# A change to a kernel

A Trainium2 kernel in raw Bass. Each change is traced through the code before it is run; then its result is given, and at the end why.

## The inputs

From the reference program:

~~~python
D_MODEL = 1024
BATCH = 1
SEQ = 128
DEPTH = 1
DEC_BATCH = 1
DEC_SEQ = 512
PAST_LEN = 128
GRID_W = 64
ROPE_BASE = 10000.0
RET_HEADS = 4
RET_DK = 128
RET_DV = 256
RET_CHUNK = 128
DIFF_HEADS = 8
DIFF_DH = 64
Q_BLOCK = 128
FFN_HIDDEN = -(-8 * D_MODEL // (3 * 256)) * 256
RET_QK_W = RET_HEADS * RET_DK
RET_V_W = RET_HEADS * RET_DV
DIFF_QK_W = DIFF_HEADS * 2 * DIFF_DH
DIFF_V_W = DIFF_HEADS * 2 * DIFF_DH
W_IN_COLS = 2 * RET_QK_W + 2 * RET_V_W + 2 * DIFF_QK_W + DIFF_V_W + 2 * D_MODEL
RMS_EPS = 1e-6
GN_EPS = 1e-5
kernel_name = "hybrid_retention_diffattn_dit_step"
~~~

The reference program's inputs, by name, type and shape:

~~~text
x_prompt: float32 [1, 128, 1024]
x_sample: float32 [1, 512, 1024]
state_ret_fwd: float32 [1, 1, 4, 128, 256]
state_ret_bwd: float32 [1, 1, 4, 128, 256]
cache_diff_k: float32 [1, 1, 128, 8, 2, 64]
cache_diff_v: float32 [1, 1, 128, 8, 128]
c: float32 [1, 1024]
c_ctx: float32 [1024]
norm1_g: float32 [1, 1024]
norm2_g: float32 [1, 1024]
w_ada: float32 [1, 1024, 6144]
b_ada: float32 [1, 6144]
w_in: float32 [1, 1024, 8192]
b_gate: float32 [1, 2048]
ret_decay_fwd: float32 [1, 4]
ret_decay_bwd: float32 [1, 4]
ret_gn_g: float32 [1, 1024]
w_ret_out: float32 [1, 1024, 1024]
diff_lambda_q1: float32 [1, 64]
diff_lambda_k1: float32 [1, 64]
diff_lambda_q2: float32 [1, 64]
diff_lambda_k2: float32 [1, 64]
diff_subln_g: float32 [1, 128]
w_diff_out: float32 [1, 1024, 1024]
w_o: float32 [1, 1024, 1024]
w_ffn_gate: float32 [1, 1024, 2816]
w_ffn_up: float32 [1, 1024, 2816]
w_ffn_down: float32 [1, 2816, 1024]
final_norm_g: float32 [1024]
~~~

## The kernel

This version passes the check below. Parts that the changes do not touch are left out, as marked.

~~~python
from contextlib import ExitStack
import numpy as np
import concourse.bass as bass
from concourse import mybir
F32 = mybir.dt.float32
F32R = mybir.dt.float32r
ACT = mybir.ActivationFunctionType
ALU = mybir.AluOpType
AX = mybir.AxisListType
P = 128
D = 1024
KT = D // P
LAT_TILES = 4
TILES = 5
LAT = LAT_TILES * P
TOK = TILES * P
HALF = TOK // 2
UC = 256
BANK = 512
RH = 4
RDV = 256
DH = 8
DHD = 64
# ... lines 24 to 31 left out
PHASES = [("qk_r", 4, "act", "act"), ("v_r", 4, "act", "act"), ("g_r", 4, "act", "act"),
          ("gate_r", 4, "act", "act"), ("gate_d", 4, "act", "act"), ("ret_out", 4, "dve", "dve"),
          ("q_d", 4, "act", "act"), ("k_d", 4, "act", "act"), ("v_d", 4, "act", "act"),
# ... lines 35 to 37 left out
def lay_out_phases():
    first, count, reader, before, start = {}, {}, {}, {}, {}
    unit, total = 0, {"act": 2, "dve": 2}
    last = [("act", 2), ("dve", 2)]
    for name, n, *readers in PHASES:
        first[name], count[name], reader[name] = unit, n, readers
        before[name] = list(last)
        start[name] = dict(total)
        same = readers[0] == readers[1]
        for s in range(2):
            last[s] = (readers[s], total[readers[s]] + (2 * n - 2 + 2 * s if same else n))
        for e in set(readers):
            total[e] += 2 * n if same else n
        unit += n
    return first, count, reader, before, start
FIRST, COUNT, READER, BEFORE, START = lay_out_phases()
ADA_FIRST = {"gate_r": 0, "gate_d": 4, "ret_out": 8, "v_d": 12}
AHEAD = 1
# ... lines 56 to 63 stand in the diff
    if r[0] == r[1]:
        return i * 4 + (START[name][r[0]] + 2 * par + j + 1)
    return i * 2 + (START[name][r[par]] + j + 1)
def unit_of(name, i, par):
# ... lines 68 to 75 stand in the diff
        ctx.enter_context(nc.sbuf_tensor("arena", [P, arena_bytes // 4], F32))
        origin = nc.sbuf_base - arena_bytes
        def at(name, kb, shape, dt=F32):
            return nc.alloc_sbuf_tensor_at(name, shape, dt, offset=origin + int(kb * KB))
        def small(name, shape, dt=F32):
            return ctx.enter_context(nc.sbuf_tensor(name, shape, dt))
        def sem(name):
            return ctx.enter_context(nc.semaphore(name))
        H, W, A, B, Y, M, S = 0, 40, 88, 128, 148, 168, 188
        h_hi = at("h_hi", H, [P, KT, TOK], F32R)
        h_lo = at("h_lo", H + 20, [P, KT, TOK], F32R)
        mod_rows = at("mod_rows", H + 24, [2, 2 * D])
# ... lines 88 to 94 stand in the diff
        mix_lo = at("mix_lo", H + 20, [P, KT, TOK], F32R)
        h2_hi = at("h2_hi", H, [P, KT, TOK], F32R)
        h2_lo = at("h2_lo", H + 20, [P, KT, TOK], F32R)
        w_raw = [at(f"w_raw{s}", W + 8 * s, [P, KT, UC]) for s in range(2)]
        w_hi = [at(f"w_hi{s}", W + 16 + 8 * s, [P, KT, UC], F32R) for s in range(2)]
        w_lo = [at(f"w_lo{s}", W + 32 + 8 * s, [P, KT, UC], F32R) for s in range(2)]
        x_nat = at("x_nat", A, [P, TILES, D])
# ... lines 102 to 106 left out
        lam_in = at("lam_in", A + 31, [P, 4, DHD])
        lam_mul = at("lam_mul", A + 32, [P, 2, DHD])
        qk_r = at("qk_r", A, [P, 2 * RH, TOK])
        v_r = at("v_r", A + 20, [P, TILES, D])
        yg_hi = at("yg_hi", A, [P, KT, TOK], F32R)
        yg_lo = at("yg_lo", A + 20, [P, KT, TOK], F32R)
        qk_d = at("qk_d", A, [P, 2 * DH, TOK])
        od_hi = at("od_hi", A, [P, KT, TOK], F32R)
        od_lo = at("od_lo", A + 20, [P, KT, TOK], F32R)
        hid_hi = at("hid_hi", A, [P, KT, TOK], F32R)
        hid_lo = at("hid_lo", A + 20, [P, KT, TOK], F32R)
        rope = at("rope", B, [P, 2, LAT])
        swapped = at("swapped", B + 4, [P, 2, LAT])
        rope_tmp = at("rope_tmp", B + 8, [P, 2, LAT])
        g_r = at("g_r", B, [P, TILES, D])
        v_d = at("v_d", B, [P, TILES, D])
        gate_row = at("gate_row", B, [P, 4, D])
        fin_g = at("fin_g", B + 16, [P, D])
        ada_a = [at(f"ada_a{s}", Y + 8 * s if s < 5 else H + 8 * (s - 5), [P, KT, UC]) for s in range(8)]
        y_nat = at("y_nat", Y, [P, TILES, D])
        gate_d = at("gate_d", Y, [P, KT, TOK])
        x1 = at("x1", Y, [P, TILES, D])
        k_fb = at("k_fb", M, [P, 2, TILES, P])
        q_fb = at("q_fb", M + 5, [P, 2, LAT_TILES, P])
        state = at("state", M + 9, [P, 2, LAT_TILES, RDV])
        s_ends = at("s_ends", M + 17, [P, 2, RDV])
        mixT = at("mixT", M, [P, KT, TOK])
        diag_r = at("diag_r", M, [P, TILES, P])
        silu_g = at("silu_g", M, [P, 2, TOK])
        hid_f = at("hid_f", M + 5, [P, 2, TOK])
        gated = at("gated", M + 10, [P, 4, UC])
        junk2 = at("junk2", M + 16, [P, D])
        kc_T = at("kc_T", S, [P, DH, P])
        decay = at("decay", S + 4, [P, RH, P])
        w_q = at("w_q", S + 6, [P, 2, RH, P])
        v_cache = at("v_cache", S + 4, [P, D])
        hf = at("hf", S + 10, [P, 3, TOK])
        ada_b = [at(f"ada_b{s}", S + 4 + 4 * s, [P, KT // 2, UC]) for s in range(2)]
        ada_acc = at("ada_acc", S + 12, [P, 2, 2, UC])
        k_head = at("k_head", S + 10, [P, TOK])
# ... lines 147 to 149 left out
        junk_o = at("junk_o", S + 8, [P, P])
        aT = at("aT", S + 10, [P, 3, TILES, P])
        ident = small("ident", [P, P])
        cols = small("cols", [P, ROWS])
        mod = small("mod", [P, 48, 2])
        silu_c = small("silu_c", [P, KT, 2])
        sc = small("sc", [P, KT, 2])
        stats = small("stats", [P, 40])
        rstd = small("rstd", [P, 40])
        pos_col = small("pos_col", [P, 2])
        w_k = small("w_k", [P, 2, RH])
# ... lines 161 to 167 stand in the diff
        ones_col = small("ones_col", [P, 1])
        mean_var = stats[:, :].rearrange("p (n c) -> p n c", c=2)
# ... lines 170 to 175 stand in the diff
            return x.rearrange("p (b c) -> p b c", b=2)
        def one_tile(x, n):
            return x[:, bass.ds(n, 1), :].rearrange("p a (b c) -> p (a b) c", b=2)
        w_landed = [sem(f"w_landed{s}") for s in range(2)]
        w_hi_done, w_lo_done = sem("w_hi_done"), sem("w_lo_done")
        mm_done = sem("mm_done")
        freed = {"act": sem("freed_act"), "dve": sem("freed_dve")}
        ld_ident, ld_rows, ld_x, ld_kc = sem("ld_ident"), sem("ld_rows"), sem("ld_x"), sem("ld_kc")
        ld_tab, ld_rope, ld_scal, ld_vc = sem("ld_tab"), sem("ld_rope"), sem("ld_scal"), sem("ld_vc")
        ld_x1, ld_fin = sem("ld_x1"), sem("ld_fin")
        ada_a_in = [sem(f"ada_a_in{s}") for s in range(8)]
        ada_b_in = [sem(f"ada_b_in{s}") for s in range(2)]
        r_ctx_out, vd_stored, k_stored, stored = sem("r_ctx_out"), sem("vd_stored"), sem("k_stored"), sem("stored")
        rows_T = sem("rows_T")
        cols_ready = sem("cols_ready")
        kc_ps, kc_done = sem("kc_ps"), sem("kc_done")
        setup_a, setup_v = sem("setup_a"), sem("setup_v")
        dve_step = sem("dve_step")
        sub_ready = sem("sub_ready")
        ada_row_ps, ada_row, ada_cols = sem("ada_row_ps"), sem("ada_row"), sem("ada_cols")
        ada_pre = sem("ada_pre")
        ada_step = sem("ada_step")
        norm = {n: {q: sem(f"{n}_{q}") for q in ("sums", "mean", "root", "scaled")}
                for n in ("norm1", "normy", "normo", "norm2", "normf")}
        n2t = {n: {q: sem(f"{n}_{q}") for q in ("ps", "f", "f2", "hi", "lo", "scale")} for n in ("h", "yg", "od", "h2")}
        rope_in, rope_mul = sem("rope_in"), sem("rope_mul")
        rope_done = sem("rope_done")
        r_k, r_kT, r_kfb, r_s, r_dec = sem("r_k"), sem("r_kT"), sem("r_kfb"), sem("r_s"), sem("r_dec")
        r_q, r_s0, r_kv, r_ends, r_state = sem("r_q"), sem("r_s0"), sem("r_kv"), sem("r_ends"), sem("r_state")
# ... lines 205 to 213 stand in the diff
        hid_h, hid_l = sem("hid_h"), sem("hid_l")
        y_done = sem("y_done")
        def act_split(act, unit, s):
            act.wait_ge(w_landed[s], (unit - s) * 8 + 16)
            act.wait_ge(mm_done, unit * 2 - 2 + AHEAD)
            act.activation(w_hi[s][:, :, :], w_raw[s][:, :, :], ACT.Copy).then_inc(w_hi_done, 1)
        def dve_split(dve, unit, s):
# ... lines 221 to 223 left out
        def pe_wait_unit(pe, name, i, par):
            r, val = BEFORE[name][par]
            pe.wait_ge(freed[r], val)
# ... lines 227 to 229 left out
        def sums_over_partitions(pe, slot, out):
            for m in range(2):
                for c in range(2):
                    last = pe.matmul(out[:, 2 * m + c:2 * m + c + 1], ada_acc[:, slot, c, m * P:(m + 1) * P],
                                     ones_col[:, :], start=True, stop=True)
            return last
        def pe_ada_sums(pe, name, i, par):
            pe.wait_ge(ada_step, i * 32 + (16 * (ADA_FIRST[name] + par) + 32))
            return sums_over_partitions(pe, par, bank(4 * par + 3, 4, HALF))
        def pe_T_unit(pe, name, i, par, hi, lo, split=None):
            for j in range(2):
                cs = slice(j * P, (j + 1) * P)
                for k in range(KT):
                    if split and par == 0 and j == 0:
                        pe.wait_ge(split[0], split[1] + k + 1)
                    for n, (w, x) in enumerate(((w_lo[par], hi), (w_hi[par], lo), (w_hi[par], hi))):
                        for h in range(2):
                            last = pe.matmul(bank(4 * par + 2 * j + h, HALF), w[:, k, cs],
# ... lines 248 to 252 left out
        def pe_N_unit(pe, name, i, par, hi, lo, kt=KT, split=None):
            for t in range(TILES):
                ts = slice(t * P, (t + 1) * P)
# ... lines 256 to 270 left out
        def pe_to_T(pe, which, src, diagonals=None):
# ... lines 272 to 290 left out
        def act_to_T_shifted(act, which, hi, shift):
            q = n2t[which]
            def modulate(k):
# ... lines 294 to 296 left out
                out, x, scale, bias = modulated(which, shift, k, 1, slice(LAT, TOK))
                act.activation(out, x, ACT.Identity, scale=scale, bias=bias).then_inc(q["f"], 1)
            act.wait_ge(q["scale"], 1)
            modulate(0)
            for k in range(KT):
# ... lines 302 to 305 left out
                act.activation(hi[:, k, :], hf[:, k % 3, :], ACT.Copy).then_inc(q["hi"], 1)
        def dve_to_T_shifted(dve, which, hi, lo, shift):
            q = n2t[which]
            dve.wait_ge(q["scale"], 1)
            for k in range(KT + 2):
                if k < KT:
# ... lines 312 to 314 left out
                    out, x, scale, bias = modulated(which, shift, k, 0, slice(0, LAT))
                    dve.tensor_scalar(out, x, scale, bias, ALU.mult, ALU.add).then_inc(q["f2"], 1)
# ... lines 317 to 320 left out
        def act_to_T(act, which, hi, scale):
            q = n2t[which]
            for k in range(KT):
                act.wait_ge(q["ps"], k + 1)
                act.activation(hi[:, k, :], in_pair(k), ACT.Copy, scale=scale(k)).then_inc(q["hi"], 1)
        def dve_to_T(dve, which, hi, lo, scale):
            q = n2t[which]
            for k in range(KT):
                dve.wait_ge(q["hi"], k + 1)
                dve.scalar_tensor_tensor(lo[:, k, :], in_pair(k), scale(k), hi[:, k, :].bitcast(F32),
                                         ALU.mult, ALU.subtract).then_inc(q["lo"], 1)
# ... lines 332 to 344 left out
        def _(sp):
# ... lines 346 to 348 left out
            sp.dma_start(x_nat[:, 0:LAT_TILES, :], a["x_sample"][0].rearrange("(t p) c -> p t c", p=P)).then_inc(ld_x, 16)
            sp.dma_start(x_nat[:, LAT_TILES, :], a["x_prompt"][0]).then_inc(ld_x, 16)
# ... lines 351 to 392 left out
            sp.wait_ge(k_stored, 16)
            sp.wait_ge(r_ctx_out, RH * 32)
        @block.gpsimd
        def _(pool):
            pool.dma_start(ident[:, :], a["const_ident"]).then_inc(ld_ident, 16)
# ... lines 398 to 412 left out
            def swap_halves(name, qk, size, first, tile0, i, par):
                pool.wait_ge(freed["act"], freed_after(name, i, par, 1))
                pool.wait_ge(rope_done, i * 2 + (first + par + AHEAD))
                tile = i * 4 + (tile0 + 2 * par)
                for r in range(0, P, size):
                    f = r + size if (r // size) % 2 == 0 else r - size
                    pool.dma_start(swapped[r:r + size, :, :], qk[f:f + size, bass.ds(tile, 2), 0:LAT]).then_inc(rope_in, 16)
            with pool.Fori(0, 2) as i:
# ... lines 421 to 424 left out
            def load_ends(h):
                for n, src in enumerate(("state_ret_fwd", "state_ret_bwd")):
                    pool.dma_start(s_ends[:, n, :], a[src][0, 0, bass.ds(h, 1)].rearrange("h k v -> k (h v)")).then_inc(r_s0, 16)
            def weigh_queries(h):
                q = qk_r[:, bass.ds(h, 1), 0:LAT].rearrange("p a (c i) -> p (a c) i", i=P)
                for n in range(2):
                    w = w_q[:, n, bass.ds(h, 1), :].to_broadcast([P, LAT_TILES, P])
                    pool.tensor_tensor(q_fb[:, n, :, :], q, w, ALU.mult).then_inc(r_q, 1)
            def place_ends():
                for n, c in enumerate((0, LAT_TILES - 1)):
# ... lines 435 to 439 left out
            with pool.Fori(0, RH - 1) as h:
# ... lines 441 to 448 left out
            for name in ("gate_r", "gate_d", "ret_out"):
                with pool.Fori(0, 2) as i:
# ... lines 451 to 454 left out
            load_ada("v_d", 0, 0)
            for name, first, tile0 in (("q_d", 4, 0), ("k_d", 8, DH)):
                with pool.Fori(0, 2) as i:
                    for par in range(2):
                        swap_halves(name, qk_d, P // 4, first, tile0, i, par)
            for i, par in ((0, 1), (1, 0), (1, 1)):
                load_ada("v_d", i, par)
            pool.wait_ge(ada_step, 16 * 17)
# ... lines 463 to 483 stand in the diff
                pool.tensor_tensor(diag[:, n, :, :], ident[:, :].unsqueeze(1).to_broadcast([P, 4, P]),
                                  mod[:, m:m + 4, (n // 2) % 2:(n // 2) % 2 + 1].to_broadcast([P, 4, P]), ALU.mult).then_inc(gb_diag, 1)
            pool.wait_ge(mix_sum, KT)
            pool.dma_start(x1[:, 0:LAT_TILES, :], a["x_sample"][0].rearrange("(t p) c -> p t c", p=P)).then_inc(ld_x1, 16)
            pool.dma_start(x1[:, LAT_TILES, :], a["x_prompt"][0]).then_inc(ld_x1, 16)
            pool.dma_start(fin_g[:, :], a["final_norm_g"].partition_broadcast(P)).then_inc(ld_fin, 16)
        @block.tensor
        def _(pe):
            pe.wait_ge(ld_ident, 16)
            pe.wait_ge(ld_rows, 8 * 16)
            pe.transpose(bank(6, ROWS), rows[0:ROWS, :], ident[0:ROWS, 0:ROWS]).then_inc(rows_T, 1)
            pe.wait_ge(ld_kc, 16)
            for h in range(DH):
                last = pe.transpose(bank(4 + h // 4, P, (h % 4) * P), k_cache[:, h * P:(h + 1) * P], ident[:, :])
# ... lines 498 to 500 left out
            def mod_columns(group, start, stop):
                pe.wait_ge(ada_row, group)
                for m in range(start, stop):
                    last = pe.transpose(bank(7, 2, 2 * m), mod_rows[0:2, m * P:(m + 1) * P], ident[0:2, 0:2])
                last.then_inc(ada_cols, 1)
            pe.wait_ge(freed["act"], 2)
            for n in range(6):
                if n == 5:
                    mod_columns(1, 0, 8)
                    pe.wait_ge(ada_pre, 32)
                    for m in range(2):
                        sums_over_partitions(pe, m, bank(7, 4, 2 * (12 + 2 * m)))
                pe.wait_ge(ada_a_in[n], 16)
                for k in range(KT):
                    last = pe.matmul(psum[0:2, n * UC:(n + 1) * UC], silu_c[:, k, :], ada_a[n][:, k, :],
# ... lines 516 to 536 left out
            def states_and_outputs(h, next_too):
# ... lines 538 to 540 left out
                for s in range(4):
# ... lines 542 to 544 left out
                    pe.matmul(bank(4 + s % 2, RDV), k_fb[:, 0, f, :], v_chunk(f), start=True, stop=True)
                    pe.matmul(bank(4 + s % 2, RDV, RDV), k_fb[:, 1, b, :], v_chunk(b), start=True, stop=True).then_inc(r_kv, 1)
# ... lines 547 to 550 left out
                for p_, c in enumerate(OUT_ORDER):
                    pe.wait_ge(r_y, h * TILES + (AHEAD + max(0, p_ - 1)))
                    out = bank(6 + p_ % 2, RDV)
                    if c < LAT_TILES:
                        pe.wait_ge(r_state, h * 3 + (2 if c in (1, 2) else 3))
                        if c in (0, LAT_TILES - 1):
# ... lines 557 to 559 left out
                    pe.matmul(out, s_dec[:, c, :], v_chunk(c), start=(c == LAT_TILES), stop=True).then_inc(r_out, 1)
# ... lines 561 to 563 left out
            with pe.Fori(0, RH - 1) as h:
# ... lines 565 to 575 left out
            pe_dense(pe, "q_d", pe_T_unit, h_hi, h_lo)
            pe_dense(pe, "k_d", pe_T_unit, h_hi, h_lo)
            pe_dense(pe, "v_d", pe_N_unit, h_hi, h_lo)
            pe.wait_ge(freed["act"], START["diff_out"]["act"])
            pe.wait_ge(rope_done, 12 + AHEAD)
            for h in range(DH):
                last = pe.transpose(bank(6 + h // 4, P, (h % 4) * P), qk_d[:, DH + h, LAT:TOK], ident[:, :])
# ... lines 583 to 645 stand in the diff
                pe.matmul(bank(n), ones[:, :], diag[:, n, :, :].rearrange("p a b -> p (a b)"),
                          start=True, stop=True).then_inc(gb_ps, 1)
            pe.wait_ge(norm["normo"]["scaled"], TILES)
            pe.wait_ge(gb_row, 8)
            pe_to_T(pe, "od", o_nat)
            pe_dense(pe, "diff_out", pe_T_unit, od_hi, od_lo, split=(n2t["od"]["lo"], 0))
            pe_dense(pe, "w_o", pe_N_unit, mix_hi, mix_lo, split=(mix_l, 0))
# ... lines 653 to 662 left out
        def _(act):
            load_rows(act, packed[4:])
            primes = iter(range(16))
            def set_table(func, **kw):
                n = next(primes)
                return act.activation(prime[:, n:n + 1], ident[:, 0:1], func, **kw)
            act.wait_ge(rows_T, 1)
            act.activation(cols[:, :], bank(6, ROWS), ACT.Copy).then_inc(cols_ready, 1)
            for n, row in enumerate((ROW_C, ROW_CCTX)):
                act.activation(silu_c[:, :, n], bank(6, KT, row), ACT.Silu).then_inc(freed["act"], 1)
            def sums(which, src, waste):
                for t in range(TILES):
                    if t:
                        act.wait_ge(norm[which]["sums"], t)
                    act.activation(waste[:, :], src[:, t, :], ACT.Square, accum_out=stats[:, t:t + 1]).then_inc(norm[which]["sums"], 1)
            def block_sums(which, done0):
                def evacuate(i, par):
                    for t in range(TILES):
                        if t in (0, LAT_TILES):
                            act.wait_ge(x1_done, i * 4 + (done0 + 2 * par + (1 if t == 0 else 2) + AHEAD))
                        act.wait_ge(norm[which]["sums"], i * (2 * TILES) + (par * TILES + t + AHEAD))
                        act.activation(junk2[:, 0:UC], x1[:, t, bass.ds(i * (2 * UC) + par * UC, UC)], ACT.Square,
                                       accum_out=stats[:, bass.ds(i * 2 + (t * 4 + par), 1)]).then_inc(norm[which]["sums"], 1)
# ... lines 686 to 693 left out
            act.activation(kc_T[:, :, :].rearrange("p a b -> p (a b)"), psum[:, 4 * BANK:6 * BANK], ACT.Copy).then_inc(kc_done, 1)
            act.wait_ge(setup_v, 1)
            act.activation(w_k[:, :, :], gam_c[:, :, :], ACT.Exp, scale=-1.0).then_inc(setup_a, 1)
            act.wait_ge(setup_v, 2)
            act.activation(stats[:, 8:16], gam_c[:, :, :].rearrange("p a b -> p (a b)"), ACT.Ln).then_inc(setup_a, 1)
            act.wait_ge(setup_v, 4)
            act.activation(lamv[:, 0:2], lamv[:, 0:2], ACT.Exp).then_inc(setup_a, 1)
            act.activation(gam_c[:, :, :], lg[:, :, :], ACT.Exp, scale=float(P)).then_inc(setup_a, 1)
            act.wait_ge(setup_v, 6)
            act.activation(w_k[:, :, :], w_k[:, :, :], ACT.Exp).then_inc(setup_a, 1)
            act.activation(decay[:, :, :], decay[:, :, :], ACT.Exp).then_inc(setup_a, 1)
            for n in range(2):
                for h in range(RH):
                    act.activation(w_q[:, n, h, :], row_pos[:, n, :], ACT.Exp, scale=lg[:, n, h:h + 1]).then_inc(setup_a, 1)
            def evacuate_rows(u, v):
                act.wait_ge(ada_row_ps, v)
                act.activation(mod_rows[:, u * UC:v * UC], psum[0:2, u * UC:v * UC], ACT.Copy).then_inc(ada_row, 1)
            evacuate_rows(0, 4)
            act.wait_ge(w_landed[0], 16)
            act.activation(w_hi[0][:, :, :], w_raw[0][:, :, :], ACT.Copy).then_inc(w_hi_done, 1)
# ... lines 714 to 729 left out
            def copy_T(name, dst, tile0, scale):
                def evacuate(i, par):
                    for j in range(2):
                        act.wait_ge(mm_done, ready(name, i, par, j))
                        act.activation(one_tile(dst, i * 4 + (tile0 + 2 * par + j)), T_tile(4 * par + 2 * j), ACT.Copy,
                                       scale=scale).then_inc(freed["act"], 1)
                return evacuate
            def copy_N(name, dst, func, after=0):
                def evacuate(i, par):
# ... lines 739 to 748 left out
                    act.activation(dst[:, LAT_TILES, bass.ds(cs, UC)], bank(4 * par + 2, UC), func).then_inc(freed["act"], 1)
# ... lines 750 to 754 left out
            def copy_keys(h):
                act.activation(k_head[:, :], qk_r[:, bass.ds(h + RH, 1), :].rearrange("p a i -> p (a i)"), ACT.Copy).then_inc(r_k, 1)
            def weigh_keys(h):
                act.wait_ge(r_kT, h + 1)
                for n in range(2):
                    act.activation(k_fb[:, n, :, :].rearrange("p a b -> p (a b)"), psum[:, 0:TOK], ACT.Copy,
                                   scale=w_k[:, n, bass.ds(h, 1)]).then_inc(r_kfb, 1)
            def store_and_evacuate(h, next_too):
# ... lines 763 to 766 left out
                act.activation(kv_ctx[:, :], bank(5), ACT.Copy).then_inc(r_ctx, 1)
# ... lines 768 to 773 left out
                for p_, c in enumerate(OUT_ORDER):
                    act.wait_ge(r_out, h * TILES + (p_ + 1))
                    act.activation(y_nat[:, c, bass.ds(h * RDV, RDV)], bank(6 + p_ % 2, RDV), ACT.Copy).then_inc(r_y, 1)
                act.wait_ge(r_ctx_out, h * 32 + 32)
            set_table(ACT.Copy).then_inc(r_y, AHEAD)
# ... lines 779 to 781 left out
            with act.Fori(0, RH - 1) as h:
# ... lines 783 to 786 left out
            def normalize_head(h):
                for t in range(TILES):
                    n, y = h * TILES + t, y_nat[:, t, bass.ds(h * RDV, RDV)]
                    act.activation(y, y, ACT.Identity, scale=rstd[:, bass.ds(n, 1)],
                                   bias=rstd[:, bass.ds(n + RH * TILES, 1)]).then_inc(y_norm, 1)
            def gate(name, dst, col0):
                def evacuate(i, par):
                    if name == "gate_r":
                        normalize_head(i * 2 + par)
                    for j in range(2):
# ... lines 797 to 800 left out
                        act.activation(one_tile(dst, tile), T_tile(4 * par + 2 * j), ACT.Sigmoid,
                                       bias=cols[:, bass.ds(tile + (ROW_BGATE + col0), 1)]).then_inc(freed["act"], 1)
                return evacuate
            set_table(ACT.Sigmoid)
            dense("gate_r", gate("gate_r", mixT, 0))
            act_to_T(act, "yg", yg_hi, gn_gain)
            dense("gate_d", gate("gate_d", gate_d, KT))
            dense("ret_out", lambda i, par: None)
            dense("q_d", copy_T("q_d", qk_d, 0, DHD ** -0.5))
            dense("k_d", copy_T("k_d", qk_d, DH, 1.0))
# ... lines 811 to 865 stand in the diff
                act.wait_ge(gb_ps, n + 1)
                act.activation(gate_row[:, n // 2, (n % 2) * BANK:(n % 2 + 1) * BANK], bank(n), ACT.Copy).then_inc(gb_row, 1)
            act.wait_ge(sub_ready, 1)
            act_to_T(act, "od", od_hi, subln_gain)
            def mix_hi_part(i, par):
                for j in range(2):
                    act.wait_ge(mix_sum, i * 4 + (2 * par + j + 1))
                    tile = i * 4 + (2 * par + j)
                    act.activation(one_tile(mix_hi, tile), one_tile(mixT, tile), ACT.Copy).then_inc(mix_h, 1)
            dense("diff_out", mix_hi_part)
            set_table(ACT.Copy).then_inc(norm["norm2"]["sums"], AHEAD)
# ... lines 877 to 880 left out
            def up(third):
                name = f"up{third}"
                def evacuate(i, par):
                    for j in range(2):
# ... lines 885 to 888 left out
                        else:
                            act.wait_ge(freed["dve"], freed_after(name, i, 1, j))
                            tile = i * 2 + j
                            act.activation(hid_hi[:, bass.ds(tile, 1), :].rearrange("p a b -> p (a b)"),
                                           hid_f[:, j, :], ACT.Copy).then_inc(hid_h, 1)
                return evacuate
            set_table(ACT.Silu)
            for third in range(3):
                dense(f"up{third}", up(third))
                if third == 2:
                    set_table(ACT.Copy).then_inc(norm["normf"]["sums"], AHEAD)
# ... lines 900 to 902 left out
        def _(dve):
# ... lines 904 to 921 left out
            def mean(which, n, scale, eps, first=0):
                dve.tensor_scalar(rstd[:, 0:n], stats[:, first:first + n], scale, eps, ALU.mult, ALU.add).then_inc(norm[which]["mean"], 1)
# ... lines 924 to 937 left out
            for t in range(TILES):
                dve.tensor_scalar(x_nat[:, t, :], x_nat[:, t, :], rstd[:, t:t + 1], None, ALU.mult).then_inc(norm["norm1"]["scaled"], 1)
            y, u, t0, t1, log1p = flat(w_k), flat(gam_c), stats[:, 16:24], stats[:, 24:32], stats[:, 8:16]
            dve.wait_ge(setup_a, 1)
            dve.tensor_scalar(u, y, 1.0, None, ALU.add).then_inc(setup_v, 1)
# ... lines 943 to 966 left out
            dve.tensor_scalar(w_k[:, :, :], w_k[:, :, :], P ** -0.5, None, ALU.mult).then_inc(setup_v, 1)
            dve.tensor_scalar(decay[:, :, :], decay[:, :, :], P ** -0.5, None, ALU.mult).then_inc(setup_v, 1)
# ... lines 969 to 981 left out
            dve.tensor_scalar(sub_gain[:, :], cols[:, ROW_SUBLN:ROW_SUBLN + 1], 1.0 - LAM_INIT, None, ALU.mult).then_inc(sub_ready, 1)
            def scales(which, m, gain):
                dve.wait_ge(dve_step, steps[0])
                (dve.scalar_tensor_tensor(sc[:, :, :], mod[:, m:m + KT, :], 1.0,
                                              cols[:, gain:gain + KT].unsqueeze(2).to_broadcast([P, KT, 2]), ALU.add, ALU.mult)
                 .then_inc(n2t[which]["scale"], 1))
# ... lines 988 to 1011 left out
            def rotate(name, qk, first, tile0, swaps, before):
                def evacuate(i, par):
                    x = qk[:, bass.ds(i * 4 + (tile0 + 2 * par), 2), 0:LAT]
                    dve.wait_ge(freed["act"], freed_after(name, i, par, 1))
                    dve.wait_ge(rope_done, i * 2 + (first + par + AHEAD))
                    dve.tensor_tensor(rope_tmp[:, :, :], x, rope[:, 0:1, :].to_broadcast([P, 2, LAT]), ALU.mult).then_inc(rope_mul, 1)
                    dve.wait_ge(rope_in, i * (32 * swaps) + (before + 16 * swaps * (par + 1)))
                    dve.tensor_tensor(swapped[:, :, :], swapped[:, :, :], rope[:, 1:2, :].to_broadcast([P, 2, LAT]), ALU.mult).then_inc(rope_mul, 1)
                    dve.wait_ge(rope_mul, i * 4 + (2 * (first + par) + 2))
                    dve.tensor_tensor(x, rope_tmp[:, :, :], swapped[:, :, :], ALU.add).then_inc(rope_done, 1)
# ... lines 1022 to 1027 left out
            with dve.Fori(0, RH) as h:
                dve.wait_ge(r_s0, h * 32 + 32)
                for s in range(3):
# ... lines 1031 to 1033 left out
                    for n, (c_to, c_from) in enumerate(((s + 1, s), (2 - s, 3 - s))):
                        last = dve.scalar_tensor_tensor(state[:, n, c_to, :], state[:, n, c_from, :] if s else s_ends[:, n, :],
                                                        gam_c[:, n, bass.ds(h, 1)], bank(4 + s % 2, RDV, n * RDV), ALU.mult, ALU.add)
                    last.then_inc(r_state, 1)
                    if s == 1:
                        dve.wait_ge(r_s, h + 1)
                        dve.tensor_tensor(s_dec[:, :, :], psum[:, 2 * BANK:2 * BANK + TOK].rearrange("p (c i) -> p c i", i=P),
                                          decay[:, bass.ds(h, 1), :].to_broadcast([P, TILES, P]), ALU.mult).then_inc(r_dec, 1)
# ... lines 1042 to 1051 left out
            dve.tensor_scalar(rstd[:, 0:n], mean_var[:, :, 1], GN_EPS, None, ALU.add).then_inc(norm["normy"]["mean"], 1)
            inverse("normy", n)
            dve.scalar_tensor_tensor(rstd[:, n:2 * n], mean_var[:, :, 0], -1.0, rstd[:, 0:n], ALU.mult, ALU.mult).then_inc(norm["normy"]["scaled"], 1)
            def gate_head(i, par):
                hs = bass.ds((i * 2 + par) * RDV, RDV)
                dve.wait_ge(y_norm, (i * 2 + par) * TILES + TILES)
                dve.tensor_tensor(y_nat[:, :, hs], y_nat[:, :, hs], g_r[:, :, hs], ALU.mult).then_inc(y_gated, 1)
# ... lines 1059 to 1062 left out
            def gated_ret(i, par):
                for j in range(2):
                    dve.wait_ge(mm_done, ready("ret_out", i, par, j))
                    if j == 1:
                        dve.tensor_copy(mod[:, bass.ds(i * 4 + (GATE1 + 2 * (ADA_FIRST["ret_out"] + par)), 2), :],
                                        bank(4 * par + 3, 4, HALF).rearrange("p (m s) -> p m s", s=2))
                    x = one_tile(mixT, i * 4 + (2 * par + j))
                    dve.tensor_tensor(x, T_tile(4 * par + 2 * j), x, ALU.mult).then_inc(freed["dve"], 1)
            dense("ret_out", gated_ret)
            ada_partial("v_d", 0, 0)
            dve.wait_ge(ld_rope, 32)
            dense("q_d", rotate("q_d", qk_d, 4, 0, 4, 128))
            dense("k_d", rotate("k_d", qk_d, 8, DH, 4, 128 + 256))
            dense("v_d", nothing, peel=1)
            dve.wait_ge(freed["act"], START["diff_out"]["act"])
            dve.wait_ge(freed["dve"], START["diff_out"]["dve"])
# ... lines 1079 to 1126 stand in the diff
            for t in range(TILES):
                x = o_nat[:, t, :].rearrange("p (h e) -> p h e", e=P)
                dve.tensor_tensor(x, x, r[:, :, t:t + 1].to_broadcast([P, DH, P]), ALU.mult).then_inc(norm["normo"]["scaled"], 1)
            dve_to_T(dve, "od", od_hi, od_lo, subln_gain)
            def mixed(i, par):
                for j in range(2):
                    tile = i * 4 + (2 * par + j)
                    g, x = one_tile(gate_d, tile), one_tile(mixT, tile)
                    dve.wait_ge(mm_done, ready("diff_out", i, par, j))
                    dve.tensor_tensor(g, T_tile(4 * par + 2 * j), g, ALU.mult).then_inc(freed["dve"], 1)
                    dve.wait_ge(freed["dve"], freed_after("diff_out", i, par, j))
                    dve.tensor_tensor(x, x, g, ALU.add).then_inc(mix_sum, 1)
# ... lines 1139 to 1144 left out
            def residual(name, g, done0):
                def evacuate(i, par):
                    cs = bass.ds(i * (2 * UC) + par * UC, UC)
                    for j in range(2):
                        dve.wait_ge(mm_done, ready(name, i, par, j))
                        nt = LAT_TILES if j == 0 else 1
                        src = bank(4 * par + 2 * j, nt * UC).rearrange("p (t c) -> p t c", c=UC) if j else \
                            psum[:, 4 * par * BANK:(4 * par + 2) * BANK].rearrange("p (t c) -> p t c", c=UC)
                        row = gate_row[:, 2 * g + j:2 * g + j + 1, cs].to_broadcast([P, nt, UC])
                        x = x1[:, 0:LAT_TILES, cs] if j == 0 else x1[:, LAT_TILES:TILES, cs]
                        dve.wait_ge(x1_done, i * 4 + (done0 + 2 * par + j + AHEAD))
                        dve.tensor_tensor(gated[:, 0:nt, :], src, row, ALU.mult).then_inc(freed["dve"], 1)
                        dve.wait_ge(freed["dve"], freed_after(name, i, par, j))
                        dve.tensor_tensor(x, x, gated[:, 0:nt, :], ALU.add).then_inc(x1_done, 1)
# ... lines 1159 to 1162 left out
            mean("norm2", TILES, 1.0 / D, RMS_EPS, first=20)
            inverse("norm2", TILES)
            for t in range(TILES):
                dve.tensor_scalar(diag_r[:, t, :], ident[:, :], rstd[:, t:t + 1], None, ALU.mult).then_inc(norm["norm2"]["scaled"], 1)
            dve_to_T_shifted(dve, "h2", h2_hi, h2_lo, SHIFT2)
            def hidden(third):
                name = f"up{third}"
                base = sum(COUNT[f"up{n}"] for n in range(third))
                def evacuate(i, par):
                    if par == 0:
                        return
                    for j in range(2):
# ... lines 1175 to 1177 left out
                        dve.tensor_tensor(in_halves(hid_f[:, j, :]), T_tile(4 + 2 * j), in_halves(silu_g[:, j, :]),
                                          ALU.mult).then_inc(freed["dve"], 1)
# ... lines 1180 to 1193 left out
            for t in range(TILES):
                dve.scalar_tensor_tensor(x1[:, t, :], x1[:, t, :], rstd[:, t:t + 1], fin_g[:, :], ALU.mult, ALU.mult).then_inc(y_done, 1)
# ... lines 1196 to 1228 left out
~~~

## The check

Each version is built for the chip and then run in the instruction-level simulator with its race detector on. The run must end, and the outputs must be finite and agree with the reference within bounds. A version can fail by a data race, a semaphore race, a deadlock, NaN or inf, wrong values, a read of memory that it has not written, or a refusal by the build. The simulator fills memory that was never written with NaN and refuses most reads of bytes that still belong to an earlier tile.

## Change 1, to the kernel above

~~~diff
--- before.py
+++ after.py
@@ -56,8 +56,7 @@
 SETUP_ACT, SETUP_DVE = 14, 8
 SHIFT1, SCALE1, GATE1, SHIFT2, SCALE2, GATE2 = (KT * n for n in range(6))
 SHIFTED = ("h", "h2")
-PBUF = (0, 1, 2, 0, 1)
-TBUF = (0, 1, 0, 1, 2)
+QT = DH * TILES
 OUT_ORDER = (4, 1, 2, 0, 3)
 def freed_after(name, i, par, j):
     r = READER[name]
@@ -68,8 +67,8 @@
     return i * 2 + (FIRST[name] + par)
 def ready(name, i, par, j):
     return i * 4 + (2 * FIRST[name] + 2 * par + j + 1 + AHEAD)
-def tile_of(h, t):
-    return h + t // TILES, t % TILES, h * TILES + t
+def keys_of(n):
+    return TOK if n % TILES < LAT_TILES else P
 def build(nc, a, o):
     with ExitStack() as ctx:
         arena_bytes = 205 * KB + 512
@@ -88,7 +87,6 @@
         o_nat = at("o_nat", H, [P, TILES, D])
         k_out = at("k_out", H + 16, [P, D])
         probs = at("probs", H + 20, [P, 3, 2, TOK])
-        qz = at("qz", H + 35, [P, TILES, 2, P])
         diag = at("diag", H + 20, [P, 8, 4, P])
         ones = at("ones", H + 36, [P, P])
         mix_hi = at("mix_hi", H, [P, KT, TOK], F32R)
@@ -161,7 +159,7 @@
         lg = small("lg", [P, 2, RH])
         gam_c = small("gam_c", [P, 2, RH])
         lamv = small("lamv", [P, 3])
-        sm = small("sm", [P, TILES, 7])
+        sm = small("sm", [P, 8, 7])
         prime = small("prime", [P, 16])
         sub_gain = small("sub_gain", [P, 1])
         spare = small("spare", [P, 3])
@@ -170,6 +168,9 @@
         psum = ctx.enter_context(nc.psum_tensor("psum", [P, 8 * BANK], F32))
         def bank(b, n=BANK, at_=0):
             return psum[:, b * BANK + at_:b * BANK + at_ + n]
+        def scores_at(n, m):
+            first = 3 * (n % 2) * BANK + m * (896 if n % TILES < LAT_TILES else 2 * BANK)
+            return psum[:, first:first + keys_of(n)]
         def T_tile(b):
             return psum[:, b * BANK:(b + 2) * BANK].rearrange("p (b c) -> p b c", b=2)[:, :, 0:HALF]
         def in_halves(x):
@@ -205,9 +206,10 @@
         r_ctx, r_out, r_y, r_bn, r_mv = sem("r_ctx"), sem("r_out"), sem("r_y"), sem("r_bn"), sem("r_mv")
         y_norm, y_gated = sem("y_norm"), sem("y_gated")
         k_ps = sem("k_ps")
-        at_z, at_qz, at_s, at_max, at_e = sem("at_z"), sem("at_qz"), sem("at_s"), sem("at_max"), sem("at_e")
-        at_r, at_f, at_a, at_T, at_aT, at_o = (sem(n) for n in ("at_r", "at_f", "at_a", "at_T", "at_aT", "at_o"))
-        at_oe = sem("at_oe")
+        k_copied = sem("k_copied")
+        at_s, at_max, at_e = sem("at_s"), sem("at_max"), sem("at_e")
+        at_r, at_f, at_w, at_a, at_T, at_aT, at_o = (sem(n) for n in ("at_r", "at_f", "at_w", "at_a", "at_T", "at_aT", "at_o"))
+        at_oc, at_oe, at_shared = sem("at_oc"), sem("at_oe"), sem("at_shared")
         ones_set, gb_diag, gb_ps, gb_row = sem("ones_set"), sem("gb_diag"), sem("gb_ps"), sem("gb_row")
         mix_sum, mix_h, mix_l = sem("mix_sum"), sem("mix_h"), sem("mix_l")
         x1_done = sem("x1_done")
@@ -463,21 +465,16 @@
             pool.dma_start(v_cache[:, :], a["cache_diff_v"][0, 0].rearrange("p h e -> p (h e)")).then_inc(ld_vc, 16)
             pool.wait_ge(freed["act"], START["diff_out"]["act"])
             pool.dma_start(o["new_diff_v"][0, 0].rearrange("p h e -> p (h e)"), v_d[:, LAT_TILES, :]).then_inc(vd_stored, 16)
-            pool.memset(qz[:, :, :, :], 0.0).then_inc(at_z, 1)
-            pool.wait_ge(at_z, 1)
-            def fill_qz(t, src):
-                for m in range(2):
-                    r = slice(m * DHD, (m + 1) * DHD)
-                    pool.tensor_copy(qz[r, t, m, :], src(r)).then_inc(at_qz, 1)
-            for t in range(TILES):
-                fill_qz(t, lambda r: qk_d[r, 0, t * P:(t + 1) * P])
-            pool.wait_ge(at_oe, 2)
+            pool.wait_ge(k_copied, 1)
             pool.dma_start(o["new_diff_k"][0, 0].rearrange("p h m d -> p (h m d)"), k_out[:, :]).then_inc(k_stored, 16)
-            with pool.Fori(1, DH) as h:
-                for t in range(TILES):
-                    pool.wait_ge(at_s, h * (2 * TILES) + (2 * t + 2 - 2 * TILES))
-                    fill_qz(t, lambda r: qk_d[r, bass.ds(h, 1), t * P:(t + 1) * P])
-            pool.wait_ge(at_T, DH * TILES)
+            for n in range(QT):
+                size = keys_of(n)
+                p0, p1 = probs[:, n % 3, 0, 0:size], probs[:, n % 3, 1, 0:size]
+                pool.wait_ge(at_f, n + 1)
+                pool.tensor_scalar(p1, p1, sm[:, n % 8, 6:7], None, ALU.mult).then_inc(at_w, 1)
+                pool.wait_ge(at_w, n + 1)
+                pool.tensor_tensor(p0, p0, p1, ALU.add).then_inc(at_a, 1)
+            pool.wait_ge(at_T, QT)
             pool.memset(ones[:, :], 1.0).then_inc(ones_set, 1)
             for n in range(8):
                 m = (GATE1 if n < 4 else GATE2) + 4 * (n % 2)
@@ -583,63 +580,54 @@
             last.then_inc(k_ps, 1)
             pe.wait_ge(ld_vc, 16)
             pe.wait_ge(kc_done, 1)
-            def scores(h0, t0, m, first=False):
-                h, t, n = tile_of(h0, t0)
-                pe.wait_ge(at_qz, n * 2 + (m + 1))
-                if not first:
-                    pe.wait_ge(at_e, n * 2 + (m - 1))
+            def scores(n):
+                h, t = n // TILES, n % TILES
+                b0 = 3 * (n % 2)
+                if n >= 2:
+                    pe.wait_ge(at_e, 2 * n - 2)
+                m0, m1 = slice(0, DHD), slice(DHD, P)
+                q = slice(t * P, (t + 1) * P)
+                k = DH + h
                 if t < LAT_TILES:
-                    k = qk_d[:, bass.ds(h + DH, 1), 0:LAT].rearrange("p a i -> p (a i)")
-                    pe.matmul(bank(2 * m), qz[:, t, m, :], k, start=True, stop=True)
-                    k = kc_T[:, bass.ds(h, 1), :].rearrange("p a i -> p (a i)")
-                    last = pe.matmul(bank(2 * m + 1, P), qz[:, t, m, :], k, start=True, stop=True)
+                    pe.matmul(bank(b0 + 1, P), qk_d[m0, h, q], kc_T[m0, h, :], start=True, stop=True).then_inc(at_shared, 1)
+                    pe.matmul(bank(b0 + 2, LAT - P), qk_d[m1, h, q], qk_d[m1, k, P:LAT], start=True, stop=True)
+                    pe.matmul(bank(b0), qk_d[m0, h, q], qk_d[m0, k, 0:LAT], start=True, stop=True)
+                    pe.matmul(bank(b0 + 2, P, LAT - P), qk_d[m1, h, q], kc_T[m1, h, :], start=True, stop=True)
+                    pe.wait_ge(at_shared, n - h + 1)
+                    last = pe.matmul(bank(b0 + 1, P, LAT - P), qk_d[m1, h, q], qk_d[m1, k, 0:P], start=True, stop=True)
                 else:
-                    k = qk_d[:, bass.ds(h + DH, 1), LAT:TOK].rearrange("p a i -> p (a i)")
-                    last = pe.matmul(bank(2 * m, P), qz[:, t, m, :], k, start=True, stop=True)
+                    pe.matmul(bank(b0, P), qk_d[m0, h, q], qk_d[m0, k, LAT:TOK], start=True, stop=True)
+                    last = pe.matmul(bank(b0 + 2, P), qk_d[m1, h, q], qk_d[m1, k, LAT:TOK], start=True, stop=True)
                 last.then_inc(at_s, 1)
-            def weights_T(h0, t0, first=False):
-                h, t, n = tile_of(h0, t0)
+            def weights_T(n):
                 pe.wait_ge(at_a, n + 1)
-                if not first:
+                if n >= 1:
                     pe.wait_ge(at_aT, n)
-                for c in range(TILES if t < LAT_TILES else 1):
-                    last = pe.transpose(bank(4 + c // 4, P, (c % 4) * P), probs[:, PBUF[t], 0, c * P:(c + 1) * P], ident[:, :])
+                for c in range(keys_of(n) // P):
+                    if c == LAT_TILES and n >= 1:
+                        pe.wait_ge(at_oe, n)
+                    last = pe.transpose(bank(6 + c // 4, P, (c % 4) * P), probs[:, n % 3, 0, c * P:(c + 1) * P], ident[:, :])
                 last.then_inc(at_T, 1)
-            def outputs(h0, t0):
-                h, t, n = tile_of(h0, t0)
+            def outputs(n):
+                h, t = n // TILES, n % TILES
                 pe.wait_ge(at_aT, n + 1)
-                pe.wait_ge(at_oe, n + (2 if t == 0 else 1))
-                out = bank(6 + t % 2, P)
-                for c in range(TILES if t < LAT_TILES else 1):
-                    if t == LAT_TILES:
-                        val = v_d[:, LAT_TILES, bass.ds(h * P, P)]
-                    else:
-                        val = v_d[:, c, bass.ds(h * P, P)] if c < LAT_TILES else v_cache[:, bass.ds(h * P, P)]
-                    last = pe.matmul(out, aT[:, TBUF[t], c, :], val, start=(c == 0),
-                                     stop=(c == LAT_TILES or t == LAT_TILES))
+                if n >= 1:
+                    pe.wait_ge(at_oe, n)
+                hs = slice(h * P, (h + 1) * P)
+                chunks = keys_of(n) // P
+                for c in range(chunks):
+                    val = v_d[:, LAT_TILES, hs] if t == LAT_TILES else v_d[:, c, hs] if c < LAT_TILES else v_cache[:, hs]
+                    last = pe.matmul(bank(7, P, 2 * P), aT[:, n % 3, c, :], val, start=(c == 0), stop=(c == chunks - 1))
                 last.then_inc(at_o, 1)
-            scores(0, 0, 0, first=True)
-            scores(0, 0, 1, first=True)
-            scores(0, 1, 0)
-            scores(0, 1, 1)
-            scores(0, 2, 0)
-            weights_T(0, 0, first=True)
-            scores(0, 2, 1)
-            with pe.Fori(0, DH - 1) as h:
-                for t in range(2, TILES + 2):
-                    scores(h, t + 1, 0)
-                    weights_T(h, t - 1)
-                    scores(h, t + 1, 1)
-                    outputs(h, t - 2)
-            for t in range(2, TILES + 2):
-                if t + 1 < TILES:
-                    scores(DH - 1, t + 1, 0)
-                if t - 1 < TILES:
-                    weights_T(DH - 1, t - 1)
-                if t + 1 < TILES:
-                    scores(DH - 1, t + 1, 1)
-                outputs(DH - 1, t - 2)
-            pe.wait_ge(at_oe, 2 + DH * TILES)
+            pe.wait_ge(k_copied, 1)
+            for slot in range(-1, QT + 4):
+                if 0 <= slot - 4:
+                    outputs(slot - 4)
+                if 0 <= slot - 3 < QT:
+                    weights_T(slot - 3)
+                if slot + 1 < QT:
+                    scores(slot + 1)
+            pe.wait_ge(at_oe, QT)
             pe.wait_ge(ones_set, 1)
             for n in range(8):
                 pe.wait_ge(gb_diag, n + 1)
@@ -811,55 +799,30 @@
             dense("v_d", copy_N("v_d", v_d, ACT.Copy, after=12))
             act.wait_ge(r_ctx_out, RH * 32)
             act.wait_ge(k_ps, 1)
-            act.activation(k_out[:, :], psum[:, 6 * BANK:8 * BANK], ACT.Copy).then_inc(at_oe, 2)
-            def exp(h0, t0, m):
-                h, t, n = tile_of(h0, t0)
-                size = TOK if t < LAT_TILES else P
-                if m == 0 and not (isinstance(h0, int) and h0 == 0 and t0 < 3):
-                    pe_read = n - (1 if t < 2 else 2)
-                    act.wait_ge(at_T, pe_read)
-                act.wait_ge(at_max, n * 2 + (m + 1))
-                act.activation(probs[:, PBUF[t], m, 0:size], psum[:, 2 * m * BANK:2 * m * BANK + size], ACT.Exp,
-                               bias=sm[:, t, m:m + 1], accum_out=sm[:, t, 2 + m:3 + m]).then_inc(at_e, 1)
-            def evacuate_T(h0, t0):
-                h, t, n = tile_of(h0, t0)
-                size = TOK if t < LAT_TILES else P
+            act.activation(k_out[:, :], psum[:, 6 * BANK:8 * BANK], ACT.Copy).then_inc(k_copied, 1)
+            def exp(n):
+                if n >= 3:
+                    act.wait_ge(at_T, n - 2)
+                act.wait_ge(at_max, n + 1)
+                size = keys_of(n)
+                for m in range(2):
+                    act.activation(probs[:, n % 3, m, 0:size], scores_at(n, m), ACT.Exp, bias=sm[:, n % 8, m:m + 1],
+                                   accum_out=sm[:, n % 8, 2 + m:3 + m]).then_inc(at_e, 1)
+            def evacuate_T(n):
+                size = keys_of(n)
                 act.wait_ge(at_T, n + 1)
-                act.activation(aT[:, TBUF[t], :, :].rearrange("p a b -> p (a b)")[:, 0:size],
-                               psum[:, 4 * BANK:4 * BANK + size], ACT.Copy).then_inc(at_aT, 1)
-            def evacuate_o(h0, t0):
-                h, t, n = tile_of(h0, t0)
-                act.wait_ge(at_o, n + 1)
-                if t == LAT_TILES:
-                    act.wait_ge(k_stored, 16)
-                act.wait_ge(at_oe, n + 2)
-                act.activation(junk_o[:, :], bank(6 + t % 2, P), ACT.Square, scale=sm[:, t, 4:5],
-                               accum_out=stats[:, bass.ds(n, 1)])
-                act.activation(o_nat[:, t, bass.ds(h * P, P)], bank(6 + t % 2, P), ACT.Copy, scale=sm[:, t, 4:5]).then_inc(at_oe, 1)
+                if n >= 3:
+                    act.wait_ge(at_o, n - 2)
+                act.activation(aT[:, n % 3, :, :].rearrange("p a b -> p (a b)")[:, 0:size],
+                               psum[:, 6 * BANK:6 * BANK + size], ACT.Copy).then_inc(at_aT, 1)
             set_table(ACT.Exp)
-            exp(0, 0, 0)
-            exp(0, 0, 1)
-            exp(0, 1, 0)
-            exp(0, 1, 1)
-            exp(0, 2, 0)
-            evacuate_T(0, 0)
-            exp(0, 2, 1)
-            with act.Fori(0, DH - 1) as h:
-                for t in range(2, TILES + 2):
-                    exp(h, t + 1, 0)
-                    evacuate_T(h, t - 1)
-                    exp(h, t + 1, 1)
-                    evacuate_o(h, t - 2)
-            for t in range(2, TILES + 2):
-                if t == TILES - 1:
+            for slot in range(QT + 3):
+                if slot >= 3:
+                    evacuate_T(slot - 3)
+                if slot < QT:
+                    exp(slot)
+                if slot == QT:
                     set_table(ACT.Sqrt)
-                if t + 1 < TILES:
-                    exp(DH - 1, t + 1, 0)
-                if t - 1 < TILES:
-                    evacuate_T(DH - 1, t - 1)
-                if t + 1 < TILES:
-                    exp(DH - 1, t + 1, 1)
-                evacuate_o(DH - 1, t - 2)
             root("normo", DH * TILES)
             act.wait_ge(vd_stored, 16)
             for n in range(8):
@@ -1079,48 +1042,35 @@
             link(dve.tensor_tensor(mod[:, GATE1:, :], mod[:, GATE1:, :],
                                    cols[:, ROW_BADA + GATE1:ROW_BADA + 48].unsqueeze(2).to_broadcast([P, 32, 2]), ALU.add))
             scales("h2", SCALE2, ROW_G2)
-            def maximum(h0, t0, m):
-                h, t, n = tile_of(h0, t0)
-                size = TOK if t < LAT_TILES else P
-                dve.wait_ge(at_s, n * 2 + (m + 1))
-                dve.reduce_max(sm[:, t, m:m + 1], psum[:, 2 * m * BANK:2 * m * BANK + size], axis=AX.X,
-                               negate=True).then_inc(at_max, 1)
-            def weights(h0, t0, part):
-                h, t, n = tile_of(h0, t0)
-                size = TOK if t < LAT_TILES else P
-                p0, p1 = probs[:, PBUF[t], 0, 0:size], probs[:, PBUF[t], 1, 0:size]
-                if part == 0:
-                    dve.wait_ge(at_e, n * 2 + 2)
-                    dve.reciprocal(sm[:, t, 4:6], sm[:, t, 2:4]).then_inc(at_r, 1)
-                    dve.wait_ge(at_r, n + 1)
-                    dve.tensor_scalar(sm[:, t, 6:7], sm[:, t, 5:6], sm[:, t, 2:3], lamv[:, 2:3], ALU.mult, ALU.mult).then_inc(at_f, 1)
-                else:
-                    dve.wait_ge(at_f, n + 1)
-                    dve.scalar_tensor_tensor(p0, p1, sm[:, t, 6:7], p0, ALU.mult, ALU.add).then_inc(at_a, 1)
-            maximum(0, 0, 0)
-            maximum(0, 0, 1)
-            maximum(0, 1, 0)
-            weights(0, 0, 0)
-            maximum(0, 1, 1)
-            weights(0, 0, 1)
-            maximum(0, 2, 0)
-            weights(0, 1, 0)
-            maximum(0, 2, 1)
-            weights(0, 1, 1)
-            with dve.Fori(0, DH - 1) as h:
-                for t in range(2, TILES + 2):
-                    maximum(h, t + 1, 0)
-                    weights(h, t, 0)
-                    maximum(h, t + 1, 1)
-                    weights(h, t, 1)
-            for t in range(2, TILES):
-                if t + 1 < TILES:
-                    maximum(DH - 1, t + 1, 0)
-                weights(DH - 1, t, 0)
-                if t + 1 < TILES:
-                    maximum(DH - 1, t + 1, 1)
-                weights(DH - 1, t, 1)
-            dve.wait_ge(at_oe, 2 + DH * TILES)
+            def maximum(n):
+                dve.wait_ge(at_s, n + 1)
+                at_, apart = 3 * (n % 2) * BANK, (896 if n % TILES < LAT_TILES else 2 * BANK)
+                both = psum[:, at_:at_ + 2 * apart].rearrange("p (m k) -> p m k", m=2)[:, :, 0:keys_of(n)]
+                dve.reduce_max(sm[:, n % 8, 0:2], both, axis=AX.X, negate=True).then_inc(at_max, 1)
+            def factor(n):
+                v = sm[:, n % 8, :]
+                dve.wait_ge(at_e, 2 * n + 2)
+                dve.reciprocal(v[:, 4:6], v[:, 2:4]).then_inc(at_r, 1)
+                dve.wait_ge(at_r, n + 1)
+                dve.tensor_scalar(v[:, 6:7], v[:, 5:6], v[:, 2:3], lamv[:, 2:3], ALU.mult, ALU.mult).then_inc(at_f, 1)
+            def evacuate_o(n):
+                h, t = n // TILES, n % TILES
+                x, r0, out = bank(7, P, 2 * P), sm[:, n % 8, 4:5], o_nat[:, t, h * P:(h + 1) * P]
+                if t == LAT_TILES:
+                    dve.wait_ge(k_stored, 16)
+                dve.wait_ge(at_o, n + 1)
+                dve.tensor_scalar(out, x, r0, None, ALU.mult).then_inc(at_oc, 1)
+                dve.wait_ge(at_oc, n + 1)
+                dve.scalar_tensor_tensor(junk_o[:, :], x, r0, out, ALU.mult, ALU.mult,
+                                         accum_out=stats[:, n:n + 1]).then_inc(at_oe, 1)
+            for slot in range(-1, QT + 4):
+                if 0 <= slot - 4:
+                    evacuate_o(slot - 4)
+                if 0 <= slot - 1 < QT:
+                    factor(slot - 1)
+                if slot + 1 < QT:
+                    maximum(slot + 1)
+            dve.wait_ge(at_oe, QT)
             mean("normo", DH * TILES, 1.0 / P, RMS_EPS)
             inverse("normo", DH * TILES)
             r = rstd[:, :].rearrange("p (h t) -> p h t", t=TILES)
~~~

### Trace

1. Hunks in order.
- Constants: `PBUF`, `TBUF` go; `QT = 40`. `tile_of` gives way to `keys_of` (640 keys for latent tiles, 128 for context).
- `qz` is removed; `sm` grows to `[P, 8, 7]`.
- `scores_at(n, m)`: banks 0-2 for even n, 3-5 for odd n; map 1 sits 896 columns on (latent) or 1024 (context).
- Semaphores: `at_z`, `at_qz` go; `k_copied`, `at_w`, `at_oc`, `at_shared` come.
- Pool: the `k_out` store waits on `k_copied`; Pool now combines `p0`, `p1`.
- PE: scores use 64-row operands of `qk_d`, `kc_T`; transposes go to banks 6-7; outputs to `bank(7, P, 2 * P)`; one unrolled slot loop.
- ACT: `exp` does both maps; `evacuate_T` reads banks 6-7; `evacuate_o` leaves.
- DVE: `maximum`, `factor`, `evacuate_o`.

2. Score layout, n = 0. Map 0 is read at columns 0:640: `bank(b0)` fills 0:512, `bank(b0 + 1, P)` fills 512:640. Map 1 is read at 896:1536: `bank(b0 + 1, P, LAT - P)` starts at 512 + 384 = 896 with keys 0:128, `bank(b0 + 2, LAT - P)` fills 1024:1408 with keys 128:512, `bank(b0 + 2, P, LAT - P)` fills 1408:1536 with cached keys. Key order matches the value chunks in `outputs`. For n = 1 everything shifts by 1536 and ends at 3072, the end of bank 5. `both` spans 1792 columns but reads only 0:640 and 896:1536 of them. For n = 4, `both` reads 0:128 and 1024:1152; for n = 9 the slice 1536:3584 is read at 1536 and 2560, banks 3 and 5. Every read column was written.

3. Row tiles. `m0` operands start at partition 0, `m1` at 64, both operands alike. The Trainium skill, page "PSUM — Partial Sum Buffer", states that writes from different row tiles must not reach one bank together. Bank b0 has only `m0`, bank b0+2 only `m1`. Bank b0+1 has both; `pe.wait_ge(at_shared, n - h + 1)` separates them. Latent tiles counted through n: n = 0 gives 1, n = 5 gives 5, n = 38 gives 32, each equal to `n - h + 1`. All matmuls have `start=True`, which clears bits but leaves data.

4. Score bank reuse. `scores(n)` waits `at_e >= 2n - 2`, both exps of n-2, which waited `at_max >= n - 1`. `exp(n)` waits `at_max >= n + 1`, so DVE and ACT never share those banks. `maximum(n + 1)` works on the other three banks. The first trips follow the unchanged `freed["act"]` wait on PE.

5. Banks 6 and 7. Users: transposes T(n) (bank 7 only at c = 4), outputs O(n) (bank 7, 256:384), ACT copy A(n) (6 and, for latent, 7), DVE E(n) (bank 7).
- PE order: slot 3 has T(0); slot 4 has O(0), T(1); slot s has O(s-4), T(s-3).
- O(n) waits `at_aT >= n + 1` and `at_oe >= n`: A(n) and E(n-1) are complete. A(n+1) waits on T(n+1), issued later; the Trainium skill, page "TensorE: Matmul & The Clock Gate", states that matmuls complete in program order.
- T(n) waits `at_aT >= n`; its bank 7 write waits `at_oe >= n`.
- Can A(n) read bank 7 while E(n-1) does? For latent n, A(n) follows T(n), which waited on E(n-1). For n = 4, 9, 39, A reads only bank 6.
- Can E(n) meet A(n+1)? The same argument holds with n+1. E(n) against A(n): ordered through O(n).
- T(n+1)'s `start` bits fall after O(n)'s group ends; no transpose lies inside a group.
- The `k_out` copy from banks 6-7 is covered by `pe.wait_ge(k_copied, 1)`.

6. `probs`, three slots. `exp(n)` waits `at_T >= n - 2`, so T(n-3) has read the slot, and T(n-3) waited `at_a >= n - 2`. Pool waits `at_f >= n + 1`; `factor(n)` waited `at_e >= 2n + 2`. The add waits `at_w >= n + 1`. The result p0 + p1·f is the earlier formula. Pool operands are all SBUF; `lamv` stays on DVE. Whether the builder takes a pointer scalar on Pool's `tensor_scalar`, the Trainium skill does not say; nothing printed forbids it.

7. `aT`, three slots. A(n) waits `at_o >= n - 2`, O(n-3). Bytes S+10 to S+17.5 KiB are unchanged.

8. `sm`, eight slots. `maximum(n)` overwrites columns 0:2 read by `exp(n-8)`; `at_s >= n + 1` implies `at_e >= 2n - 2`. `exp(n)` overwrites 2:4 read by `factor(n-8)`; T(n-3) implies Pool n-3, hence `at_f >= n - 2`. `factor(n)` overwrites column 4, read by E(n-8), and 6, read by Pool n-8. `exp(n)` on ACT follows A(n-3), which waited `at_o >= n - 5`; O(n-6) waited `at_oe >= n - 6`, covering E(n-7) and earlier. Pool n-8 is covered by `at_T`. E(n) reads column 4 after `at_o`, which descends from `at_f`.

9. DVE `evacuate_o`. The second instruction reads `out` after `at_oc >= n + 1`. The sum is (x·r0)·out, the square of the scaled output, as before. One PSUM tensor input only. `junk_o` is rewritten each trip: E(n) waits `at_o >= n + 1`, O(n) waited `at_oe >= n`, which closes the write-after-write that the removed `act.wait_ge(at_oe, n + 2)` closed. `o_nat[:, 4, :]` shares bytes with `k_out` (H+16); `dve.wait_ge(k_stored, 16)` guards it. `stats` index n = 5h + t matches `(h t)`. Earlier readers of `stats` and of `h_hi` precede through PE's chain or `rope_done`, as for the ACT writer before; the retention lines in between are left out. `mean` follows `dve.wait_ge(at_oe, QT)`.

10. Deadlock. DVE slot s: E(s-4) needs O(s-4), which needs A(s-4) from ACT slot s-1, which needs T(s-4) from PE slot s-1. T(s-3) needs E(s-4), first in DVE's slot, and Pool s-3, after `factor(s-3)` in slot s-2. `scores(s+1)` needs `exp(s-1)` from slot s-1, as does `factor(s-1)`. `exp(s)` needs `maximum(s)` from slot s-1 and T(s-3). No wait points forward. Pool issues the `k_out` store before its loop; E(4) gets 16. Ends: slot 43 runs O(39), E(39); ACT slot 42 runs A(39); `at_oe` and `at_T` reach 40.

11. Semaphores. Each new one has a single incrementing engine and monotone waits. `at_oe` lost its initial 2 and all waits dropped the offset. The count grows by two; the total cannot be formed with lines left out. `sm` grows by 84 bytes per partition, beside an arena of 205 KiB + 512; `cols` depends on `ROWS`, whose line is left out, so no sum is formed.

12. After the loop. `diag` and `ones` overlay `probs`; Pool waits `at_T >= 40`. The `gb_ps` matmuls over banks 0-7 follow `at_oe >= 40`, which implies every A, exp and maximum. The Sqrt `set_table` at slot 40 follows `exp(39)`; only copies remain.

13. No printed line leaves an access unordered or a wait unmet. The riskiest new accesses are the shared bank 7, closed by `pe.wait_ge(at_oe, n)` at c = 4, and the mixed row tiles in bank b0+1, closed by `at_shared`. Remaining doubt lies with space and build checks that cannot be settled here. The forecast is a pass.

Verdict before the run: it passes the check (chance of passing: 70 in 100).

### Result

The version passed the check. It also gave the right result on a Trainium2 chip.

## Why change 1 passed

A near version failed with a data race:

~~~text
PsumBankConflict: PSUM bank conflict (core 0): PE WRITE(psum) and the earlier PE WRITE(psum) both use PSUM bank 1, partitions 0-31, and nothing orders them: the earlier instruction is PE instruction #4098 and engine PE is only synchronized with PE instructions through #4097. PSUM collision: two Tensor Engine matmuls from different row tiles (stationary operands at SBUF partitions 0 and 64, tiling mode 64x128) write the same PSUM bank quadrant (partitions 0-127 and 0-127) without ordering. The PE array runs different row tiles of one tiling mode concurrently; on trn2 this is NRT error 1004 (PSUM_COLLISION) at 4 or more fp32 columns per matmul and silently wrong sums at 1-2 columns.
[cut]
~~~

From that version to this one:

~~~diff
--- before.py
+++ after.py
@@ -210,5 +210,5 @@
         at_s, at_max, at_e = sem("at_s"), sem("at_max"), sem("at_e")
         at_r, at_f, at_w, at_a, at_T, at_aT, at_o = (sem(n) for n in ("at_r", "at_f", "at_w", "at_a", "at_T", "at_aT", "at_o"))
-        at_oc, at_oe = sem("at_oc"), sem("at_oe")
+        at_oc, at_oe, at_shared = sem("at_oc"), sem("at_oe"), sem("at_shared")
         ones_set, gb_diag, gb_ps, gb_row = sem("ones_set"), sem("gb_diag"), sem("gb_ps"), sem("gb_row")
         mix_sum, mix_h, mix_l = sem("mix_sum"), sem("mix_h"), sem("mix_l")
@@ -590,8 +590,9 @@
                 k = DH + h
                 if t < LAT_TILES:
-                    pe.matmul(bank(b0 + 1, P), qk_d[m0, h, q], kc_T[m0, h, :], start=True, stop=True)
+                    pe.matmul(bank(b0 + 1, P), qk_d[m0, h, q], kc_T[m0, h, :], start=True, stop=True).then_inc(at_shared, 1)
                     pe.matmul(bank(b0 + 2, LAT - P), qk_d[m1, h, q], qk_d[m1, k, P:LAT], start=True, stop=True)
                     pe.matmul(bank(b0), qk_d[m0, h, q], qk_d[m0, k, 0:LAT], start=True, stop=True)
                     pe.matmul(bank(b0 + 2, P, LAT - P), qk_d[m1, h, q], kc_T[m1, h, :], start=True, stop=True)
+                    pe.wait_ge(at_shared, n - h + 1)
                     last = pe.matmul(bank(b0 + 1, P, LAT - P), qk_d[m1, h, q], qk_d[m1, k, 0:P], start=True, stop=True)
                 else:
~~~

The change drops `qz` and feeds 64-row operands straight from `qk_d` and `kc_T`. The `m0` and `m1` score matmuls therefore run on different row tiles, at partitions 0 and 64. Bank b0 takes only `m0` and bank b0+2 only `m1`. Bank b0+1 takes both: `bank(b0 + 1, P)` from `m0` and `bank(b0 + 1, P, LAT - P)` from `m1`.

The deciding rule is in the Trainium skill, page "PSUM — Partial Sum Buffer", and the message repeats it. Different row tiles of one tiling mode may not write one bank and quadrant together, and queue order does not separate them.

The near version lacked `.then_inc(at_shared, 1)` and `pe.wait_ge(at_shared, n - h + 1)`. Its message names PSUM bank 1, stationary operands at partitions 0 and 64, and the earlier PE instruction #4098. Bank 1 is b0+1 for even n, and these two matmuls are the only score matmuls that write it from both row tiles; they first meet at n = 0. Three matmuls issued in between and disjoint columns (0:128 and 384:512) did not order them.

Here the increment sits on the `m0` matmul itself. The wait value counts latent tiles: 1 at n = 0, 5 at n = 5, 32 at n = 38. The earlier kernel used full 128-row operands, so it had one row tile.

The trace in hindsight. The forecast was right. Step 3 decided it: it named bank b0+1 as the one shared by both row tiles and closed it with `at_shared`. Its counts 1, 5 and 32 recount correctly. Step 12 is false in one point: `ones` does not overlay `probs`. `probs` takes 15 KiB, H+20 to H+35, and `ones` starts at H+36, in bytes of the removed `qz`; only `diag` overlays `probs`. The slip did not touch the forecast.

The pass settles the doubts left open on the build: Pool's pointer-scalar `tensor_scalar` (step 6), and the semaphore total and SBUF space (step 11). Step 9 rested partly on left-out retention lines for the earlier readers of `stats` and `h_hi`, and step 11 on the left-out `ROWS`; the check reported nothing there. The chip run gave the right result for this version; no chip run of the near version is shown.

To carry over. When a change splits matmuls into operands that start at different SBUF partitions (row tiles), list the PSUM banks each tile writes. Any bank and quadrant written by two tiles of one tiling mode needs the first matmul known complete before the second, by a wait (such as one on a semaphore incremented by the first matmul) or an explicit drain, whatever the columns or the matmuls in between.
